# A change to a kernel

A Trainium2 kernel in raw Bass. Each change is traced through the code before it is run; then its result is given, and at the end why.

## The inputs

From the reference program:

~~~python
D_MODEL = 1024
BATCH = 1
SEQ = 512
DEPTH = 2
CTX_LEN = 256
GRID_W = 64
HEAD_DIM = 64
D_MIX = D_MODEL
GROUP_W = D_MIX // 4
Q_BLOCK = 128
ROPE_THETA = 10000.0
NORM_EPS = 1e-6
D_FF = 2816
MLA_HEADS = 4
MLA_Q_RANK = 256
MLA_KV_RANK = 128
MLA_NOPE = 64
MLA_ROPE = 32
MLA_V = 64
RWKV_HEADS = 4
RWKV_N = 64
RWKV_W_LORA = 32
RWKV_A_LORA = 32
RWKV_G_LORA = 64
RWKV_LNX_EPS = 64e-5
NA_HEADS = 4
NA_WIN_R = 8
NA_WIN_C = 16
GQA_Q_HEADS = 4
GQA_KV_HEADS = 2
MLA_COLS = MLA_Q_RANK + MLA_KV_RANK + MLA_ROPE
RWKV_COLS = 3 * GROUP_W + 2 * RWKV_W_LORA + 2 * RWKV_A_LORA + RWKV_G_LORA
NA_COLS = 3 * GROUP_W
GQA_COLS = (GQA_Q_HEADS + 2 * GQA_KV_HEADS) * HEAD_DIM
N_IN_COLS = MLA_COLS + RWKV_COLS + NA_COLS + GQA_COLS
MIX_SPLITS = [MLA_COLS, MLA_COLS + RWKV_COLS, MLA_COLS + RWKV_COLS + NA_COLS]
kernel_name = 'hybrid_parallel_group_diffusion_trunk'
~~~

The reference program's inputs, by name, type and shape:

~~~text
x: float32 [1, 512, 1024]
c: float32 [1, 1024]
ctx: float32 [1, 256, 1024]
c_ctx: float32 [1024]
w_mod: float32 [2, 1024, 9216]
b_mod: float32 [2, 9216]
norm_ffn1: float32 [2, 1024]
ffn1_w_gu: float32 [2, 1024, 5632]
ffn1_w_down: float32 [2, 2816, 1024]
norm_mix: float32 [2, 1024]
w_in: float32 [2, 1024, 2656]
w_out: float32 [2, 1024, 1024]
mla_q_norm: float32 [2, 256]
mla_kv_norm: float32 [2, 128]
mla_w_uq: float32 [2, 256, 384]
mla_w_ukv: float32 [2, 128, 512]
mla_qn: float32 [2, 96]
mla_kn: float32 [2, 96]
rwkv_shift: float32 [2, 2, 960]
rwkv_w0: float32 [2, 2, 256]
rwkv_w2: float32 [2, 2, 32, 256]
rwkv_a0: float32 [2, 2, 256]
rwkv_a2: float32 [2, 2, 32, 256]
rwkv_g2: float32 [2, 64, 256]
rwkv_k_k: float32 [2, 256]
rwkv_k_a: float32 [2, 256]
rwkv_r_k: float32 [2, 4, 64]
rwkv_lnx_g: float32 [2, 256]
rwkv_lnx_b: float32 [2, 256]
na_qn: float32 [2, 64]
na_kn: float32 [2, 64]
na_rpb: float32 [2, 4, 15, 31]
gqa_qn: float32 [2, 64]
gqa_kn: float32 [2, 64]
norm_ffn2: float32 [2, 1024]
ffn2_w_gu: float32 [2, 1024, 5632]
ffn2_w_down: float32 [2, 2816, 1024]
~~~

## The kernel

This version passes the check below. Parts that the changes do not touch are left out, as marked.

~~~python
from contextlib import ExitStack
import numpy as np
import concourse.bass as bass
from concourse import mybir
F32 = mybir.dt.float32
F32R = mybir.dt.float32r
ACT = mybir.ActivationFunctionType
ALU = mybir.AluOpType
AXX = mybir.AxisListType.X
P = 128
D_MODEL, SEQ, CTX, DEPTH, D_FF = 1024, 512, 256, 2, 2816
GRID_W, HEAD = 64, 64
# ... lines 13 to 15 left out
NTP = 784
LAT, CTXT = slice(0, SEQ), slice(SEQ, NT)
NF = D_FF // P
NFH = NF // 2
NTT = NT // P
# ... lines 21 to 24 left out
CH = 64
NCH = NT // CH
# ... lines 27 to 38 left out
CONSTS = ["ident", "ones", "ones64", "rot_g", "rot_m", "sel_kr", "ident2"]
class Signal:
    def __init__(self, sem, first=0):
        self.sem, self.base = sem, first
    def at(self, n):
        return self.base + n
    def phase_end(self, n):
        self.base += n
def build_trunk(nc, A):
    with ExitStack() as ctx:
        start = (nc.sbuf_base + 63) // 64 * 64
        R_H = start
        R_N = R_H + KD * NT * 4
        R_G = R_N + 2 * KD * NTP * 4
        R_W = R_G + 2 * NFH * NT * 4
        R_T = R_W + 6 * NFH * P * 4
        arena_size = nc.sbuf_usable_end - start
        ctx.enter_context(nc.sbuf_tensor("arena", [P, (arena_size - 64) // 4], F32))
        place = {"T": R_T}
        def at(name, shape, off, dt=F32):
            return nc.alloc_sbuf_tensor_at(name, shape, dt, offset=off)
        def tmp(name, shape, dt=F32):
            n = 4 * int(np.prod(shape[1:]))
            t = at(name, shape, place["T"], dt)
            place["T"] += (n + 31) // 32 * 32
            assert place["T"] <= start + arena_size, (name, place["T"])
            return t
        TOK = NT * 4
# ... lines 67 to 80 left out
        K_ = {n: const[:, i, :] for i, n in enumerate(CONSTS)}
# ... lines 82 to 102 left out
        ps = ctx.enter_context(nc.psum_tensor("ps", [P, 8, 512], F32))
        psf = ps[:, :, :].rearrange("p a b -> p (a b)")
# ... lines 105 to 114 left out
        def sem(name, first=0):
# ... lines 116 to 156 left out
        def split_hi(act, s, kt, use):
            act.wait_ge(raw_loaded[s].sem, 16 * use + raw_loaded[s].at(16))
            act.wait_ge(block_done[s].sem, block_done[s].at(use))
            act.activation(w_hi[s][:, 0:kt, :].rearrange("p k n -> p (k n)"), raw[s][:, 0:kt * P],
                           ACT.Copy).then_inc(hi_ready[s].sem, 1)
        def split_lo(dve, s, kt, use):
            dve.wait_ge(hi_ready[s].sem, hi_ready[s].at(use + 1))
            dve.tensor_tensor(w_lo[s][:, 0:kt, :].rearrange("p k n -> p (k n)"), raw[s][:, 0:kt * P],
                              w_hi[s][:, 0:kt, :].rearrange("p k n -> p (k n)").bitcast(F32),
                              ALU.subtract).then_inc(lo_ready[s].sem, 1)
# ... lines 167 to 171 left out
        def product(pe, s, kt, out, mov_hi, mov_lo, nt, tile_ready=None, spans=None, before=0):
            spans = spans or ([(0, 512, 0), (512, NT, 512)] if nt == NT else [(0, 512, 0)])
            for k in range(kt):
                if tile_ready is not None:
                    pe.wait_ge(tile_ready.sem, tile_ready.at(before + k + 1))
# ... lines 177 to 197 left out
        def copy_cond(act, banks):
            for w, bank in enumerate(banks):
                act.wait_ge(cond_spread.sem, cond_spread.at(w + 1))
                act.activation(cond_rows[:, w, :], psf[:, bank * 512:bank * 512 + D_MODEL],
                               ACT.Copy).then_inc(cond_copied.sem, 1)
# ... lines 203 to 208 left out
        def mod_slot(dve, l, buf, j, before, last_buf, last_uses):
            dve.wait_ge(mod_loaded[buf].sem, before * 16 + mod_loaded[buf].at(16))
# ... lines 211 to 231 left out
        def mod_finish(dve, l, bank, j0, j1, n):
            a = COLS["bmod"][0]
            for w in range(2):
                dve.tensor_tensor(mod[l][:, w, j0:j1],
                                  ps[:, bank, 2 * j0:2 * j1].rearrange("p (j w) -> p w j", w=2)[:, w, :],
                                  cols[l][:, a + j0:a + j1], ALU.add).then_inc(mod_ready.sem, 1)
# ... lines 238 to 242 left out
        def setup():
            n_setup = [0]
            with nc.Block() as block:
# ... lines 246 to 256 left out
                def _(pool):
# ... lines 258 to 261 left out
                    for k in range(1, KD - 1):
# ... lines 263 to 265 left out
                        pool.tensor_tensor(sum_sq[:, 0:NT], sum_sq[:, 0:NT], h_sq[:, :], ALU.add).then_inc(sq_summed.sem, 1)
# ... lines 267 to 277 left out
                def _(dve):
                    dve.memset(ps[:, 0:MOD_FIRST // FIRST_GROUP, :], 0.0).then_inc(mod_zeroed.sem, 1)
                    dve.wait_ge(cond_step.sem, 1)
                    dve.scalar_tensor_tensor(out=cond[:, 1, :], in0=cond[:, 0, :], scalar=1.0, in1=c_raw[:, :],
                                             op0=ALU.add, op1=ALU.mult).then_inc(cond_ready.sem, 1)
                    dve.wait_ge(cond_ready.sem, 1)
                    dve.tensor_scalar(cond[:, 2, :], cond[:, 1, :], 0.5, None, ALU.mult).then_inc(cond_ready.sem, 1)
                    for g in range(MOD_FIRST // FIRST_GROUP):
                        dve.wait_ge(mod_first_ready.sem, g + 1)
                        dve.tensor_copy(mod_row_first[:, g * 512:(g + 1) * 512], ps[:, g, :]).then_inc(mod_copied.sem, 1)
# ... lines 288 to 327 left out
        def shifts_hi(act, l, part, nt, o=0):
            act.wait_ge(moda_ready.sem, moda_ready.at(2 * o + 2))
            act.activation(hn_hi[:, :, nt:nt + 2], shifts_of(l, part), ACT.Copy).then_inc(hn_hi_ready.sem, 1)
        def shifts_lo(dve, l, part, nt, o=0):
# ... lines 332 to 335 left out
            dve.tensor_tensor(hn_lo[:, :, nt:nt + 2], shifts_of(l, part), hn_hi[:, :, nt:nt + 2].bitcast(F32),
                              ALU.subtract).then_inc(hn_lo_ready.sem, 1)
# ... lines 338 to 365 left out
        def sums_dve(dve, nt, half):
# ... lines 367 to 369 left out
            dve.tensor_tensor(sum_sq[:, 0:nt], sum_sq[:, 0:nt], h_sq[:, 0:nt], ALU.add).then_inc(sum_ready.sem, 1)
# ... lines 371 to 373 left out
        def square_residual(pool, s, tile, n, summed, first=False):
# ... lines 375 to 382 left out
            pool.tensor_tensor(sum_sq[:, 0:NT], sum_sq[:, 0:NT], h_sq[:, :], ALU.add).then_inc(sq_summed.sem, 1)
# ... lines 384 to 407 left out
        def ffn(l, which, nt, following, mod_plan=None, more=True, fresh=False, nxt=None):
# ... lines 409 to 414 left out
            with nc.Block() as block:
# ... lines 416 to 444 left out
                def _(act):
# ... lines 446 to 454 left out
                    def gate_up(i, half, last):
# ... lines 456 to 467 left out
                        act.activation(g_hi[:, bass.ds(i, 1), 0:nt].rearrange("p a t -> p (a t)"), glu[:, 0:nt],
                                       ACT.Copy).then_inc(g_hi_ready.sem, 1)
# ... lines 470 to 489 left out
                def _(dve):
# ... lines 491 to 500 left out
                    def gate_up(i, half, last):
# ... lines 502 to 508 left out
                        dve.scalar_tensor_tensor(out=tanh_g[:, 0:nt], in0=tanh_g[:, 0:nt], scalar=1.0, in1=gate[:, 0:nt],
                                                 op0=ALU.add, op1=ALU.mult).then_inc(silu_ready.sem, 1)
# ... lines 511 to 524 left out
                        dve.tensor_tensor(g_lo[:, bass.ds(i, 1), 0:nt].rearrange("p a t -> p (a t)"), glu[:, 0:nt],
                                          g_hi[:, bass.ds(i, 1), 0:nt].rearrange("p a t -> p (a t)").bitcast(F32),
                                          ALU.subtract).then_inc(g_lo_ready.sem, 1)
# ... lines 528 to 555 left out
                def _(pe):
# ... lines 557 to 570 left out
                    for half in range(2):
# ... lines 572 to 575 left out
                        def down(i, first):
                            for s in range(2):
# ... lines 578 to 581 left out
                                product(pe, s, NFH, ps_slot[s], g_hi, g_lo, nt, g_lo_ready if first and s == 0 else None,
                                        before=half * NFH)
# ... lines 584 to 689 left out
        def out_proj(l, nt, following, nxt, spread):
            pairs = KD // 2
            COND_BANKS = (4, 6)
            with nc.Block() as block:
# ... lines 694 to 703 left out
                def _(act):
                    split_hi(act, 0, KD, 0)
                    for k in range(KD):
                        act.activation(g_hi[:, k, 0:nt], mix[:, k, 0:nt], ACT.Copy).then_inc(mix_hi_ready.sem, 1)
# ... lines 708 to 720 left out
                def _(dve):
                    split_lo(dve, 0, KD, 0)
                    for k in range(KD):
                        dve.wait_ge(mix_hi_ready.sem, mix_hi_ready.at(k + 1))
                        dve.tensor_tensor(g_lo[:, k, 0:nt], mix[:, k, 0:nt], g_hi[:, k, 0:nt].bitcast(F32),
                                          ALU.subtract).then_inc(mix_lo_ready.sem, 1)
# ... lines 727 to 801 left out
        def qkv(l):
# ... lines 803 to 811 left out
            with nc.Block() as block:
# ... lines 813 to 819 left out
                def _(act):
# ... lines 821 to 840 left out
                    for gi, g in enumerate(groups):
# ... lines 842 to 846 left out
                        if gi == 0:
                            for m in range(N_PROJ):
                                act.wait_ge(proj_ready.sem, proj_ready.at(m + 1))
                                ps_proj = ps_projs[m % 2]
                                if m < 8:
                                    dst = (q_mla[m] if m < 4 else k_mla[m - 4])[0:MLA_D, :]
                                    act.activation(dst, ps_proj[0:MLA_D, :], ACT.Copy).then_inc(proj_copied.sem, 1)
                                else:
                                    act.activation(v_mla[:, 3 * (m - 8):3 * (m - 7), :].rearrange("p a b -> p (a b)"),
                                                   ps_proj, ACT.Copy).then_inc(proj_copied.sem, 1)
                            act.wait_ge(proj_copied.sem, proj_copied.at(N_PROJ))
                @block.tensor
                def _(pe):
# ... lines 860 to 866 left out
                    def sums(n):
                        tiles, rows, ones = units[n][0:3]
                        M = rows.stop
# ... lines 870 to 890 left out
                    def projections():
# ... lines 892 to 894 left out
                        for m in range(N_PROJ):
# ... lines 896 to 913 left out
                            else:
                                for j in range(3):
                                    tt = 3 * (m - 8) + j
# ... lines 917 to 940 left out
                def _(dve):
# ... lines 942 to 952 left out
                    def apply_rope(n):
# ... lines 954 to 966 left out
                        dve.tensor_tensor(tiles[0][:, LAT], rot_c[rows, r % 2, :], rot_s[rows, :],
                                          ALU.add).then_inc(roped.sem, 1)
# ... lines 969 to 987 left out
        def attention(l, nt):
# ... lines 989 to 1016 left out
            with nc.Block() as block:
# ... lines 1018 to 1065 left out
                def _(act):
                    for n in range(N + 3):
# ... lines 1068 to 1075 left out
                        if 1 <= n <= N:
# ... lines 1077 to 1081 left out
                            act.activation(probs_t[:, m % 2, k0:NT], ps_t[:, k0:NT], ACT.Copy).then_inc(probs_t_ready.sem, 1)
                        if group_end(n - 3):
# ... lines 1084 to 1086 left out
                            act.activation(mix[:, t:t + 2, qt * P:(qt + 1) * P],
                                           ps[:, 6 + m % 2, P:3 * P].rearrange("p (a b) -> p a b", b=P),
                                           ACT.Copy).then_inc(mix_ready.sem, 1)
# ... lines 1090 to 1110 left out
                def _(dve):
                    a, b = COLS["mu0"]
                    a1, b1 = COLS["mu1"]
                    dve.tensor_tensor(keep[:, :], cols[l][:, a:b], cols[l][:, a1:b1], ALU.add).then_inc(keep_ready.sem, 1)
                    dve.wait_ge(keep_ready.sem, keep_ready.at(1))
                    dve.tensor_scalar(keep[:, :], keep[:, :], -1.0, 1.0, ALU.mult, ALU.add).then_inc(keep_ready.sem, 1)
                    for n in range(N + 3):
                        if n < N:
# ... lines 1119 to 1121 left out
                            if has_bias(n):
                                b0 = (7 - 2 * qt - 1) * GRID_W
                                dve.tensor_tensor(ps_s[n % 2][:, LAT], ps_s[n % 2][:, LAT], bias[:, hd, b0:b0 + SEQ],
                                                  ALU.add).then_inc(biased.sem, 1)
# ... lines 1126 to 1130 left out
                        if 2 <= n <= N + 1:
# ... lines 1132 to 1140 left out
                            dve.tensor_scalar(o_nat[:, g % 2, hd * HEAD:(hd + 1) * HEAD], ps[:, 6 + m % 2, 0:HEAD],
                                              stats[:, 8 + m % 4:9 + m % 4], None, ALU.mult).then_inc(o_ready.sem, 1)
            for x, n in ((scores_ready, N), (biased, biases[N]), (max_ready, N), (exp_ready, N), (probs_turned, N),
                         (probs_t_ready, N), (pv_ready, N), (sum_inverted, N), (o_ready, N), (o_turned, N // 4),
                         (mix_ready, N // 4), (keep_ready, 2), (shift_step, 4 * SHIFTED)):
# ... lines 1146 to 1152 stand in the diff
        k_nat = tmp("k_nat", [P, NTT, P])
        state = tmp("state", [P, 2, CH])
        chunk_decay = tmp("chunk_decay", [P, 2, NCH])
# ... lines 1156 to 1163 stand in the diff
        a_mv = at("a_mv", [P, UNITS, P], R_G + 19 * TOK)
        b_nat = at("b_nat", [P, NTT, P], R_G + 21 * TOK)
        r_eff = at("r_eff", [P, NT], R_G)
# ... lines 1167 to 1174 stand in the diff
        f.append(tmp("f6", [P, NT]))
        y_sum = [at(f"y_sum{i}", [P, NT], R_N + (2 + i) * TOK) for i in range(2)]
        kd_sum = [at(f"kd_sum{i}", [P, NT], R_N + (KD + 2 + i) * TOK) for i in range(2)]
# ... lines 1178 to 1186 left out
        wkv_scores, wkv_masked = sem("wkv_scores"), sem("wkv_masked")
        lx_ready, lx_masked, step_ready, x_ready = sem("lx_ready"), sem("lx_masked"), sem("inv_step"), sem("x_ready")
        mv_ready, mv_copied, w_ready, w_copied = sem("mv_ready"), sem("mv_copied"), sem("w_ready"), sem("w_copied")
        chunk_ready, reff_ready, yloc_copied, trans_ready, sadd_copied = (
# ... lines 1191 to 1194 left out
        def rwkv(l, nt, following):
# ... lines 1196 to 1198 left out
            slots = [psf[:, i * 1024:i * 1024 + NT] for i in range(4)]
            GROUPS, LEVELS = 3, 6
            UG = UNITS // GROUPS
            CTX_CH = list(range(SEQ // CH, NCH))
            LAT_CH = list(range(SEQ // CH))
# ... lines 1204 to 1209 stand in the diff
                dve.wait_ge(gate_tanh.sem, gate_tanh.at(2 * r + 1))
                if r >= 1:
                    dve.wait_ge(features.sem, features.at(r))
                    dve.wait_ge(exps_out.sem, exps_out.at(5 * r))
                link(dve.tensor_scalar(f[2][:, :], f[0][:, :], 0.5, 0.5, ALU.mult, ALU.add))
                dve.tensor_tensor_scan(f[3][:, :], scan_ones[:, :], f[2][:, :], 0.0, ALU.mult,
                                       ALU.add).then_inc(gates_ready.sem, 1)
                dve.wait_ge(gate_tanh.sem, gate_tanh.at(2 * r + 2))
                link(dve.tensor_scalar(f[0][:, :], f[1][:, :], 0.5, 0.5, ALU.mult, ALU.add))
                dve.tensor_scalar(f[1][:, :], f[0][:, :], col("ka", hp), ka_rest[:, hp:hp + 1], ALU.mult,
                                  ALU.add).then_inc(gates_ready.sem, 1)
            def feature_products(eng, link, r, before_keys=None):
# ... lines 1222 to 1250 left out
            with nc.Block() as block:
                @block.sync
                def _(sp):
                    sp.dma_start(lora[:, :], A["lora"][l]).then_inc(lora_loaded.sem, 16)
                    sp.dma_start(scan_ones[:, :], A["scan"]).then_inc(scan_loaded.sem, 16)
                    sp.dma_start(masks[:, :, :, :], A["masks"]).then_inc(mix_loaded.sem, 16)
# ... lines 1257 to 1259 left out
                def _(act):
                    own = [0]
                    def link(ins):
                        own[0] += 1
                        ins.then_inc(a_step.sem, 1)
                        act.wait_ge(a_step.sem, a_step.at(own[0]))
                    link(act.activation(u[0:64, U_WA, :], u[0:64, U_WA, :], ACT.Tanh))
                    act.activation(u[0:64, U_GD, :], u[0:64, U_GD, :], ACT.Tanh, scale=0.5).then_inc(tanh_done.sem, 1)
                    def copy_mv(r):
                        act.wait_ge(mv_ready.sem, mv_ready.at(r + 1))
                        act.activation(a_mv[:, :, 64:128], slots[2].rearrange("p (a b) -> p a b", b=64),
                                       ACT.Copy).then_inc(mv_copied.sem, 1)
                    def gate_tanhs(r):
                        hp, d = ROUNDS[r]
                        for i in range(2):
                            act.wait_ge(lora_ready.sem, lora_ready.at(2 * r + i + 1))
                            c = 4 * i + 2 * d + hp
                            act.activation(f[i][:, :], slots[i], ACT.Tanh, scale=0.5,
                                           bias=half_bias[:, c:c + 1]).then_inc(gate_tanh.sem, 1)
                    def decays(r):
# ... lines 1280 to 1286 stand in the diff
                        if r == 0:
                            act.wait_ge(kk_raw.sem, kk_raw.at(4))
                        act.activation(bk[:, 0, :], through[:, :], ACT.Exp, scale=G_DECAY).then_inc(exps_out.sem, 1)
                        act.activation(bk_end[:, 0, :], rest[:, :], ACT.Exp, scale=-G_DECAY).then_inc(exps_out.sem, 1)
                        act.activation(chunk_decay[:, r % 2, :], f[3][:, CH - 1::CH], ACT.Exp,
                                       scale=-G_DECAY).then_inc(exps_out.sem, 1)
                    def copy_natural(r):
                        for i in range(4):
                            act.wait_ge(nat_turned.sem, nat_turned.at(4 * r + i + 1))
                            src = slots[2 + i % 2]
                            if i == 0:
                                dst = a_mv[:, :, 0:64]
# ... lines 1299 to 1301 left out
                            act.activation(dst, src, ACT.Copy).then_inc(nat_copied.sem, 1)
                    for hp in range(2):
                        act.wait_ge(kk_raw.sem, kk_raw.at(hp + 1))
                        act.activation(bk[:, hp, :], kk_n[:, hp, :], ACT.Square).then_inc(rsq_ready.sem, 1)
# ... lines 1306 to 1310 left out
                    for hp in range(2):
                        act.activation(bk[:, hp, :], bk[:, hp, :], ACT.Exp, scale=-0.5).then_inc(rsq_ready.sem, 1)
                    decays(0)
                    copy_natural(0)
                    for r, (hp, d) in enumerate(ROUNDS):
# ... lines 1316 to 1320 left out
                        for g in range(GROUPS):
                            gs = slice(g * UG, (g + 1) * UG)
                            act.wait_ge(w_ready.sem, w_ready.at(GROUPS * r + g + 1))
                            act.activation(neg_w[:, gs, :], ps[:, 2 + g, :].rearrange("p (a b) -> p a b", b=P),
                                           ACT.Copy, scale=-1.0).then_inc(w_copied.sem, 1)
                        act.wait_ge(chunk_ready.sem, chunk_ready.at(2 * r + 1))
# ... lines 1327 to 1333 stand in the diff
                    for hp in range(2):
                        act.wait_ge(fin_v.sem, fin_v.at(3 * hp + 1))
                        act.activation(f[1][:, :], f[0][:, :], ACT.Square).then_inc(fin_a.sem, 1)
                        act.wait_ge(fin_ps.sem, fin_ps.at(3 * hp + 3))
                        link(act.activation(f[2][:, :], slots[1], ACT.Ln, bias=small[:, EPS_LNX:EPS_LNX + 1],
# ... lines 1339 to 1341 left out
                def _(pe):
# ... lines 1343 to 1350 left out
                    def turn(r, m):
                        hp = ROUNDS[r][0]
                        i, tt = m // NTT, m % NTT
# ... lines 1354 to 1367 left out
                    for hp in range(2):
                        pe.wait_ge(rsq_ready.sem, rsq_ready.at(hp + 1))
                        for a, e in spans:
                            mm = pe.matmul(slots[2 + hp][:, a:e], K_["ones64"], bk[:, hp, a:e], start=True, stop=True)
                        mm.then_inc(sums_ready.sem, 1)
                    for m in range(4 * NTT):
                        turn(0, m)
# ... lines 1375 to 1390 stand in the diff
                            for g in range(GROUPS):
                                q = GROUPS * li + g
                                if li >= 1:
                                    pe.wait_ge(x_ready.sem, x_ready.at(X0 + q - GROUPS + 1))
                                if q >= 2:
                                    if q - 2 < GROUPS:
                                        pe.wait_ge(x_ready.sem, x_ready.at(X0 + q - 1))
                                    else:
# ... lines 1399 to 1413 stand in the diff
                                if r + 1 < len(ROUNDS):
                                    pe.wait_ge(gate_tanh.sem, gate_tanh.at(2 * (r + 1) + 2))
                                pe.wait_ge(mv_copied.sem, mv_copied.at(r + 1))
                            for g in range(GROUPS):
# ... lines 1418 to 1433 stand in the diff
                        for c in range(NCH):
                            tt, b = c // 2, c % 2
                            cc = slice(tt * CH, (tt + 1) * CH)
                            for j in range(2):
                                n = 2 * tt + j
                                pe.matmul(ps[hr(j), 2 + b, cc], neg_w[hr(b), n, 0:64], b_nat[hr(b), tt, hr(j)],
                                          start=True, stop=True)
                                pe.matmul(ps[hr(j), 4 + b, cc], b_nat[hr(b), tt, hr(j)], neg_w[hr(b), n, 64:128],
                                          start=True, stop=False)
# ... lines 1443 to 1454 stand in the diff
                            pe.wait_ge(state_ready.sem, state_ready.at(r * NCH + i + 1))
                            if i < NCH - 1:
                                for j in range(2):
                                    mm = pe.matmul(ps[hr(j), 2 + i % 2, 0:CH], trans[hr(j), c, :], state[hr(j), i % 2, :],
                                                   start=True, stop=True)
                                mm.then_inc(state_mm.sem, 1)
                            if i == 0:
                                pe.wait_ge(yloc_copied.sem, yloc_copied.at(r + 1))
                                pe.wait_ge(reff_ready.sem, reff_ready.at(r + 1))
                            for j in range(2):
                                mm = pe.matmul(slots[0][hr(j), c * CH:(c + 1) * CH], state[hr(j), i % 2, :],
# ... lines 1466 to 1491 left out
                def _(dve):
                    own = [0]
                    def link(ins):
                        own[0] += 1
                        ins.then_inc(v_step.sem, 1)
                        dve.wait_ge(v_step.sem, v_step.at(own[0]))
# ... lines 1498 to 1505 left out
                    dve.tensor_scalar(u[0:64, U_GD, :], u[0:64, U_GD, :], 0.5, 0.5, ALU.mult,
                                      ALU.add).then_inc(tanh_done.sem, 1)
                    def scale_keys():
                        for hp in range(2):
                            dve.wait_ge(rsq_ready.sem, rsq_ready.at(2 + hp + 1))
                            dve.tensor_tensor(kk_n[:, hp, :], kk_n[:, hp, :], bk[:, hp, :], ALU.mult).then_inc(kk_raw.sem, 1)
                        dve.wait_ge(kk_raw.sem, kk_raw.at(4))
                    dve.wait_ge(scan_loaded.sem, scan_loaded.at(16))
                    gates(dve, link, 0)
# ... lines 1515 to 1535 stand in the diff
                        for li in range(1, LEVELS):
                            for g in range(GROUPS):
# ... lines 1538 to 1544 stand in the diff
                            for g in range(GROUPS):
                                gs = slice(g * UG, (g + 1) * UG)
                                dve.wait_ge(step_ready.sem, step_ready.at(S0 + GROUPS * (li - 1) + g + 1))
# ... lines 1548 to 1556 stand in the diff
                        i2 = K_["ident2"][:, 0:CH].rearrange("p (a b) -> p a b", a=1).broadcast_to([P, NCH, CH])
                        cd = chunk_decay[:, r % 2, :].rearrange("p (a b) -> p a b", b=1).broadcast_to([P, NCH, CH])
                        dve.wait_ge(exps_out.sem, exps_out.at(5 * r + 5))
                        link(dve.tensor_tensor(trans[:, :, :], i2, cd, ALU.mult))
                        dve.wait_ge(chunk_ready.sem, chunk_ready.at(2 * r + 1))
                        dve.tensor_tensor(trans[:, :, :].rearrange("p (t b) c -> p t b c", b=2), by_chunk(2),
# ... lines 1563 to 1569 stand in the diff
                            dve.tensor_tensor(state[:, (i + 1) % 2, :], ps[:, 2 + i % 2, 0:CH], s_add[:, c, :],
                                              ALU.add).then_inc(state_ready.sem, 1)
                        dve.wait_ge(y_ready.sem, y_ready.at(r + 1))
                        dve.wait_ge(yloc_copied.sem, yloc_copied.at(r + 1))
                        if d == 0:
                            dve.tensor_tensor(y_sum[hp][:, :], slots[0], y_loc[:, :], ALU.add).then_inc(round_done.sem, 1)
                        else:
                            link(dve.tensor_tensor(y_loc[:, :], slots[0], y_loc[:, :], ALU.add))
                            dve.tensor_tensor(y_sum[hp][:, :], y_sum[hp][:, :], y_loc[:, :],
                                              ALU.add).then_inc(round_done.sem, 1)
                        dve.wait_ge(round_done.sem, round_done.at(r + 1))
                    for hp in range(2):
# ... lines 1582 to 1584 left out
                        dve.scalar_tensor_tensor(out=f[0][:, :], in0=slots[0], scalar=-1.0 / HEAD, in1=y_sum[hp][:, :],
                                                 op0=ALU.mult, op1=ALU.add).then_inc(fin_v.sem, 1)
# ... lines 1587 to 1595 left out
                        dve.tensor_tensor(mix[:, 2 + hp, :], f[0][:, :], slots[3], ALU.mult).then_inc(fin_v.sem, 1)
                    own_v[0] = own[0]
                @block.gpsimd
                def _(pool):
                    own = [0]
                    def link(ins):
                        own[0] += 1
                        ins.then_inc(p_step.sem, 1)
                        pool.wait_ge(p_step.sem, p_step.at(own[0]))
                    for r in range(1, len(ROUNDS)):
                        feature_products(pool, link, r)
                    own_p[0] = own[0]
            LINKS_A = 1 + 2 + 2
# ... lines 1609 to 1615 stand in the diff
                         (state_ready, 4 * NCH), (state_mm, 4 * (NCH - 1)), (y_ready, 4), (round_done, 4),
                         (fin_ps, 6), (fin_v, 6), (fin_a, 4)):
                x.phase_end(n)
# ... lines 1619 to 1660 left out
    A = {}
# ... lines 1662 to 1710 left out
def constants():
    f = np.float32
    eye = np.eye(P, dtype=f)
# ... lines 1714 to 1716 left out
        at = offset
# ... lines 1718 to 1726 left out
    ident2 = np.zeros((P, P), f)
# ... lines 1728 to 1730 left out
    A = {"consts": np.ascontiguousarray(np.stack([mats[n] for n in CONSTS], 1))}
# ... lines 1732 to 1739 left out
    def table(axes):
        c, s = [], []
        for axis, w in axes:
            hf = w // 2
            inv = (f(10000.0) ** (-np.arange(hf, dtype=f) / f(hf))).astype(f)
            ang = (pos[axis][None, :] * inv[:, None]).astype(f)
            c += [np.cos(ang)] * 2
            s += [np.sin(ang)] * 2
        return np.concatenate(c, 0).astype(f), np.concatenate(s, 0).astype(f)
    cg, sg = table([("row", 32), ("col", 32)] * 2)
    cm, sm = table([("row", 16), ("col", 16)])
# ... lines 1751 to 1765 stand in the diff
            hi_, lo_ = (i // m) % 2 == 1, (i // m) % 2 == 0
# ... lines 1767 to 1773 stand in the diff
    from concourse.bass_utils import run_bass_kernel_spmd
    arrays = layout(**{k: np.asarray(v) for k, v in inputs.items()})
    nc = bacc.Bacc("TRN2", target_bir_lowering=False, num_devices=1)
    A = {n: nc.dram_tensor(n, a.shape, mybir.dt.from_np(a.dtype), kind="ExternalInput").ap()
         for n, a in arrays.items()}
# ... lines 1779 to 1782 left out
    return np.ascontiguousarray(y.transpose(2, 1, 0)).reshape(1, SEQ, D_MODEL)
~~~

## The check

Each version is built for the chip and then run in the instruction-level simulator with its race detector on. The run must end, and the outputs must be finite and agree with the reference within bounds. A version can fail by a data race, a semaphore race, a deadlock, NaN or inf, wrong values, a read of memory that it has not written, or a refusal by the build. The simulator fills memory that was never written with NaN and refuses most reads of bytes that still belong to an earlier tile. The race detector takes semaphore waits and drains, with what follows from them, as order. Queue order serves between TensorE's matmuls and transposes, except in the row-tile case below; on another engine it does not order a compute instruction's write after an earlier compute instruction's read, whatever the distance. It also counts as data races, when nothing orders them, two engines on one PSUM bank and 32-partition quadrant, reads included; two matmuls from different row tiles of one tiling mode into one bank and quadrant; and two Pool instructions in which different Q7 cores both read or both write the same 16 partitions, the cores being counted from each operand's start partition. A wait on an engine's compute instruction covers its earlier compute instructions. Most reads of SBUF or PSUM bytes last written under another tensor's name are refused, padding included.

## Change 1, to the kernel above

~~~diff
--- before.py
+++ after.py
@@ -1146,7 +1146,7 @@
                 x.phase_end(n)
         place["T"] = T0
         N_MASK = 11
-        masks = tmp("masks", [P, 2, N_MASK, P])
+        masks = tmp("masks", [P, 2, N_MASK, CH])
         scan_ones = tmp("scan_ones", [P, NT])
         kk_n = tmp("kk_n", [P, 2, NT])
         lora = tmp("lora", [P, 512])
@@ -1156,8 +1156,8 @@
         half_bias = tmp("half_bias", [P, 8])
         ka_rest = tmp("ka_rest", [P, 2])
         UNITS = 2 * NTT
-        x_inv = at("x_inv", [P, UNITS, P], R_G)
-        xt_inv = at("xt_inv", [P, UNITS, P], R_G + 2 * TOK)
+        x_inv = at("x_inv", [P, UNITS, CH], R_G)
+        xt_inv = at("xt_inv", [P, UNITS, CH], R_G + 2 * TOK)
         ar = at("ar", [P, 3, NT], R_G + 12 * TOK)
         bk = at("bk", [P, 2, NT], R_G + 15 * TOK)
         bk_end = at("bk_end", [P, 2, NT], R_G + 17 * TOK)
@@ -1167,8 +1167,8 @@
         y_loc = at("y_loc", [P, NT], R_G + TOK)
         trans = at("trans", [P, NCH, CH], R_G + 2 * TOK)
         s_add = at("s_add", [P, NCH, CH], R_G + 3 * TOK)
-        sc = at("sc", [P, UNITS, 4, P], R_W)
-        lx = at("lx", [P, UNITS, P], R_W + 8 * TOK)
+        sc = at("sc", [P, UNITS, 4, CH], R_W)
+        lx = at("lx", [P, UNITS, CH], R_W + 8 * TOK)
         neg_w = at("neg_w", [P, UNITS, P], R_W + 8 * TOK)
         v_rw = at("v_rw", [P, NTT, P], R_W + 10 * TOK)
         f = [at(f"f{i}", [P, NT], R_N + (KD + k) * TOK) for i, k in enumerate((0, 1, 4, 5, 6, 7))]
@@ -1204,6 +1204,7 @@
             ORDER = [CTX_CH + LAT_CH, CTX_CH[::-1] + LAT_CH[::-1]]
             hr = lambda j: slice(64 * j, 64 * j + 64)
             by_chunk = lambda bank: ps[:, bank:bank + 2, 0:NTT * CH].rearrange("p b (t c) -> p t b c", c=CH)
+            chunked = lambda x: x.rearrange("p (t b c) -> p t b c", b=2, c=CH)
             spans = ((0, 512), (512, NT))
             def gates(dve, link, r):
                 hp, d = ROUNDS[r]
@@ -1280,7 +1281,7 @@
                         hp, d = ROUNDS[r]
                         before, through, rest = (f[4], f[3], f[5]) if d == 0 else (f[5], f[6], f[4])
                         if r >= 1:
-                            act.wait_ge(wkv_scores.sem, wkv_scores.at(r * UNITS))
+                            act.wait_ge(wkv_scores.sem, wkv_scores.at(r * NTT))
                         act.wait_ge(exps_in.sem, exps_in.at(r + 1))
                         act.activation(ar[:, 0, :], before[:, :], ACT.Exp, scale=-G_DECAY).then_inc(exps_out.sem, 1)
                         act.activation(ar[:, 1 + r % 2, :], through[:, :], ACT.Exp, scale=-G_DECAY).then_inc(exps_out.sem, 1)
@@ -1327,7 +1328,7 @@
                         act.activation(s_add[:, :, :].rearrange("p (t b) c -> p t b c", b=2), by_chunk(4),
                                        ACT.Copy).then_inc(sadd_copied.sem, 1)
                         act.wait_ge(chunk_ready.sem, chunk_ready.at(2 * r + 2))
-                        act.activation(y_loc[:, :], slots[0], ACT.Copy).then_inc(yloc_copied.sem, 1)
+                        act.activation(chunked(y_loc), by_chunk(0), ACT.Copy).then_inc(yloc_copied.sem, 1)
                         if r + 1 < len(ROUNDS):
                             copy_natural(r + 1)
                     act.preload_act_table_set("natural_log_exp_and_others")
@@ -1375,16 +1376,16 @@
                     for r, (hp, d) in enumerate(ROUNDS):
                         if r >= 1:
                             pe.wait_ge(round_done.sem, round_done.at(r))
-                        for n in range(UNITS):
-                            tt, j = n // 2, n % 2
-                            t = slice(tt * P, (tt + 1) * P)
-                            if n >= 4:
-                                pe.wait_ge(wkv_masked.sem, wkv_masked.at(r * UNITS + n - 3))
+                        for tt in range(NTT):
+                            if tt >= 2:
+                                pe.wait_ge(wkv_masked.sem, wkv_masked.at(r * NTT + tt - 1))
                             for i in range(2):
-                                mm = pe.matmul(ps[:, n % 4, i * 256:(i + 1) * 256], bk[hr(j), i, t],
-                                               ar[hr(j), 0:2 + r % 2:1 + r % 2, t], start=True, stop=True)
+                                for j, b in ((0, 0), (1, 1), (0, 1), (1, 0)):
+                                    c = slice(tt * P + b * CH, tt * P + (b + 1) * CH)
+                                    mm = pe.matmul(ps[hr(b), 2 * (tt % 2) + j, i * P:(i + 1) * P], bk[hr(j), i, c],
+                                                   ar[hr(j), 0:2 + r % 2:1 + r % 2, c], start=True, stop=True)
                             mm.then_inc(wkv_scores.sem, 1)
-                        pe.wait_ge(wkv_masked.sem, wkv_masked.at((r + 1) * UNITS))
+                        pe.wait_ge(wkv_masked.sem, wkv_masked.at((r + 1) * NTT))
                         pe.wait_ge(nat_copied.sem, nat_copied.at(4 * r + 4))
                         X0, M0, S0 = r * GROUPS * LEVELS, r * GROUPS * (LEVELS - 1), r * GROUPS * (LEVELS - 1)
                         for li in range(LEVELS):
@@ -1399,15 +1400,18 @@
                                         pe.wait_ge(lx_masked.sem, lx_masked.at(M0 + q - 1 - GROUPS))
                                 for i in range(UG):
                                     n = g * UG + i
-                                    mm = pe.matmul(ps[:, 6 + q % 2, i * P:(i + 1) * P], sc[:, n, 0, :],
-                                                   K_["ident"] if li == 0 else x_inv[:, n, :], start=True, stop=True)
+                                    for b in range(2):
+                                        mm = pe.matmul(ps[hr(b), 6 + q % 2, i * CH:(i + 1) * CH], sc[hr(b), n, 0, :],
+                                                       K_["ident"][hr(b), hr(b)] if li == 0 else x_inv[hr(b), n, :],
+                                                       start=True, stop=True)
                                 mm.then_inc(lx_ready.sem, 1)
                             if li == 0:
                                 if r + 1 < len(ROUNDS):
                                     low_rank(r + 1)
                                 for n in range(UNITS):
-                                    mm = pe.matmul(slots[2][:, n * 64:(n + 1) * 64], sc[:, n, 2, :],
-                                                   v_rw[:, n // 2, hr(n % 2)], start=True, stop=True)
+                                    for b in range(2):
+                                        mm = pe.matmul(slots[2][hr(b), n * CH:(n + 1) * CH], sc[hr(b), n, 2, :],
+                                                       v_rw[hr(b), n // 2, hr(n % 2)], start=True, stop=True)
                                 mm.then_inc(mv_ready.sem, 1)
                                 continue
                             if li == 1:
@@ -1418,16 +1422,20 @@
                                 pe.wait_ge(lx_masked.sem, lx_masked.at(M0 + GROUPS * (li - 1) + g + 1))
                                 for i in range(UG):
                                     n = g * UG + i
+                                    o = slice(i * CH, (i + 1) * CH)
                                     if li < LEVELS - 1:
-                                        pe.matmul(ps[:, g, i * P:(i + 1) * P], xt_inv[:, n, :], lx[:, n, :], start=True,
-                                                  stop=True)
-                                    mm = pe.matmul(ps[:, 3 + g, i * P:(i + 1) * P], lx[:, n, :], xt_inv[:, n, :],
-                                                   start=True, stop=True)
+                                        for b in range(2):
+                                            pe.matmul(ps[hr(b), g, o], xt_inv[hr(b), n, :], lx[hr(b), n, :], start=True,
+                                                      stop=True)
+                                    for b in range(2):
+                                        mm = pe.matmul(ps[hr(b), 3 + g, o], lx[hr(b), n, :], xt_inv[hr(b), n, :],
+                                                       start=True, stop=True)
                                 mm.then_inc(step_ready.sem, 1)
                         pe.wait_ge(x_ready.sem, x_ready.at(X0 + GROUPS * LEVELS))
                         for n in range(UNITS):
-                            mm = pe.matmul(psf[:, 1024 + n * P:1024 + (n + 1) * P], xt_inv[:, n, :], a_mv[:, n, :],
-                                           start=True, stop=True)
+                            for b in range(2):
+                                mm = pe.matmul(psf[hr(b), 1024 + n * P:1024 + (n + 1) * P], xt_inv[hr(b), n, :],
+                                               a_mv[hr(b), n, :], start=True, stop=True)
                             if n % UG == UG - 1:
                                 mm.then_inc(w_ready.sem, 1)
                         pe.wait_ge(w_copied.sem, w_copied.at(GROUPS * (r + 1)))
@@ -1443,12 +1451,17 @@
                                 mm = pe.matmul(ps[hr(j), 4 + b, cc], k_nat[hr(b), tt, hr(j)], v_rw[hr(b), tt, hr(j)],
                                                start=False, stop=True)
                         mm.then_inc(chunk_ready.sem, 1)
-                        for n in range(UNITS):
-                            tt, j = n // 2, n % 2
-                            t = slice(tt * P, (tt + 1) * P)
-                            pe.matmul(slots[3][hr(j), t], neg_w[:, n, 0:64], sc[:, n, 1, :], start=True, stop=True)
-                            pe.matmul(slots[0][hr(j), t], neg_w[:, n, 64:128], sc[:, n, 1, :], start=True, stop=False)
-                            mm = pe.matmul(slots[0][hr(j), t], v_rw[:, tt, hr(j)], sc[:, n, 3, :], start=False, stop=True)
+                        for c in range(NCH):
+                            tt, b = c // 2, c % 2
+                            cc = slice(tt * CH, (tt + 1) * CH)
+                            for j in range(2):
+                                n = 2 * tt + j
+                                pe.matmul(ps[hr(j), 6 + b, cc], neg_w[hr(b), n, 0:64], sc[hr(b), n, 1, :], start=True,
+                                          stop=True)
+                                pe.matmul(ps[hr(j), b, cc], neg_w[hr(b), n, 64:128], sc[hr(b), n, 1, :], start=True,
+                                          stop=False)
+                                mm = pe.matmul(ps[hr(j), b, cc], v_rw[hr(b), tt, hr(j)], sc[hr(b), n, 3, :], start=False,
+                                               stop=True)
                         mm.then_inc(chunk_ready.sem, 1)
                         pe.wait_ge(trans_ready.sem, trans_ready.at(r + 1))
                         for i, c in enumerate(ORDER[d]):
@@ -1515,21 +1528,23 @@
                     feature_products(dve, link, 0, scale_keys)
                     dve.wait_ge(mix_loaded.sem, mix_loaded.at(16))
                     for r, (hp, d) in enumerate(ROUNDS):
-                        for n in range(UNITS):
-                            dve.wait_ge(wkv_scores.sem, wkv_scores.at(r * UNITS + n + 1))
-                            dve.tensor_tensor(sc[:, n, :, :].rearrange("p a b -> p (a b)"), ps[:, n % 4, :],
-                                              masks[:, d, 0:4, :].rearrange("p a b -> p (a b)"),
-                                              ALU.mult).then_inc(wkv_masked.sem, 1)
-                        dve.wait_ge(wkv_masked.sem, wkv_masked.at((r + 1) * UNITS))
+                        for tt in range(NTT):
+                            bank = 2 * (tt % 2)
+                            dve.wait_ge(wkv_scores.sem, wkv_scores.at(r * NTT + tt + 1))
+                            dve.tensor_tensor(sc[:, 2 * tt:2 * tt + 2, :, :].rearrange("p n a b -> p n (a b)"),
+                                              ps[:, bank:bank + 2, 0:4 * CH],
+                                              masks[:, d:d + 1, 0:4, :].rearrange("p o a b -> p o (a b)").broadcast_to(
+                                                  [P, 2, 4 * CH]), ALU.mult).then_inc(wkv_masked.sem, 1)
+                        dve.wait_ge(wkv_masked.sem, wkv_masked.at((r + 1) * NTT))
                         M0, S0 = r * GROUPS * (LEVELS - 1), r * GROUPS * (LEVELS - 1)
-                        eye = K_["ident"].rearrange("p (a b) -> p a b", a=1).broadcast_to([P, UG, P])
+                        eye = K_["ident2"][:, 0:CH].rearrange("p (a b) -> p a b", a=1).broadcast_to([P, UG, CH])
                         def mask(i):
-                            return masks[:, d, i:i + 1, :].broadcast_to([P, UG, P])
+                            return masks[:, d, i:i + 1, :].broadcast_to([P, UG, CH])
                         for g in range(GROUPS):
                             gs = slice(g * UG, (g + 1) * UG)
                             dve.tensor_tensor(xt_inv[:, gs, :], sc[:, gs, 0, :], mask(5), ALU.mult)
                             dve.wait_ge(lx_ready.sem, lx_ready.at(r * GROUPS * LEVELS + g + 1))
-                            link(dve.tensor_tensor(x_inv[:, gs, :], ps[:, 6 + g % 2, :].rearrange("p (a b) -> p a b", b=P),
+                            link(dve.tensor_tensor(x_inv[:, gs, :], ps[:, 6 + g % 2, 0:UG * CH].rearrange("p (a b) -> p a b", b=CH),
                                                    mask(4), ALU.mult))
                             dve.tensor_tensor(xt_inv[:, gs, :], xt_inv[:, gs, :], eye, ALU.add)
                             dve.tensor_tensor(x_inv[:, gs, :], x_inv[:, gs, :], eye, ALU.add).then_inc(x_ready.sem, 1)
@@ -1538,7 +1553,7 @@
                                 q = GROUPS * li + g
                                 gs = slice(g * UG, (g + 1) * UG)
                                 dve.wait_ge(lx_ready.sem, lx_ready.at(r * GROUPS * LEVELS + q + 1))
-                                dve.tensor_tensor(lx[:, gs, :], ps[:, 6 + q % 2, :].rearrange("p (a b) -> p a b", b=P),
+                                dve.tensor_tensor(lx[:, gs, :], ps[:, 6 + q % 2, 0:UG * CH].rearrange("p (a b) -> p a b", b=CH),
                                                   mask(5 + li), ALU.mult).then_inc(lx_masked.sem, 1)
                             if li == 1 and r + 1 < len(ROUNDS):
                                 gates(dve, link, r + 1)
@@ -1548,9 +1563,9 @@
                                 dve.wait_ge(x_ready.sem, x_ready.at(r * GROUPS * LEVELS + GROUPS * (li - 1) + g + 1))
                                 if li < LEVELS - 1:
                                     dve.tensor_tensor(x_inv[:, gs, :], x_inv[:, gs, :],
-                                                      ps[:, g, :].rearrange("p (a b) -> p a b", b=P), ALU.subtract)
+                                                      ps[:, g, 0:UG * CH].rearrange("p (a b) -> p a b", b=CH), ALU.subtract)
                                 dve.tensor_tensor(xt_inv[:, gs, :], xt_inv[:, gs, :],
-                                                  ps[:, 3 + g, :].rearrange("p (a b) -> p a b", b=P),
+                                                  ps[:, 3 + g, 0:UG * CH].rearrange("p (a b) -> p a b", b=CH),
                                                   ALU.subtract).then_inc(x_ready.sem, 1)
                         dve.memset(state[:, 0, :], 0.0).then_inc(state_ready.sem, 1)
                         dve.wait_ge(w_ready.sem, w_ready.at(GROUPS * (r + 1)))
@@ -1563,7 +1578,7 @@
                                           trans[:, :, :].rearrange("p (t b) c -> p t b c", b=2),
                                           ALU.add).then_inc(trans_ready.sem, 1)
                         dve.wait_ge(chunk_ready.sem, chunk_ready.at(2 * r + 2))
-                        dve.tensor_tensor(r_eff[:, :], slots[3], ar[:, 1 + r % 2, :], ALU.add).then_inc(reff_ready.sem, 1)
+                        dve.tensor_tensor(chunked(r_eff), by_chunk(6), chunked(ar[:, 1 + r % 2, :]), ALU.add).then_inc(reff_ready.sem, 1)
                         dve.wait_ge(sadd_copied.sem, sadd_copied.at(r + 1))
                         for i, c in enumerate(ORDER[d][:-1]):
                             dve.wait_ge(state_mm.sem, state_mm.at(r * (NCH - 1) + i + 1))
@@ -1609,7 +1624,7 @@
             for x, n in ((lora_loaded, 16), (scan_loaded, 16), (mix_loaded, 16), (a_step, LINKS_A), (v_step, own_v[0]), (p_step, own_p[0]),
                          (tanh_done, 2), (kk_raw, 4), (rsq_ready, 4), (sums_ready, 2), (lora_ready, 8), (gate_tanh, 8),
                          (gates_ready, 8), (exps_in, 4), (exps_out, 20), (features, 4), (nat_turned, 16), (nat_copied, 16),
-                         (wkv_scores, 4 * UNITS), (wkv_masked, 4 * UNITS), (lx_ready, 4 * GROUPS * LEVELS),
+                         (wkv_scores, 4 * NTT), (wkv_masked, 4 * NTT), (lx_ready, 4 * GROUPS * LEVELS),
                          (lx_masked, 4 * GROUPS * (LEVELS - 1)), (step_ready, 4 * GROUPS * (LEVELS - 1)),
                          (x_ready, 4 * GROUPS * LEVELS), (mv_ready, 4), (mv_copied, 4), (w_ready, 4 * GROUPS), (w_copied, 4 * GROUPS),
                          (chunk_ready, 8), (reff_ready, 4), (yloc_copied, 4), (trans_ready, 4), (sadd_copied, 4),
@@ -1751,15 +1766,14 @@
     o, z = np.ones((64, SEQ), f), np.zeros((64, SEQ), f)
     pad = np.zeros((32, SEQ), f)
     A["rope"] = np.ascontiguousarray(np.stack([cg, sg, np.concatenate([o, cm, pad]), np.concatenate([z, sm, pad])], 1))
-    i = np.arange(P)
-    same = (i[:, None] // CH) == (i[None, :] // CH)
+    i = np.arange(CH)
     scan = np.ones((P, NT), f)
     scan[:, ::CH] = 0
     A["scan"] = scan
     M = []
     for d in range(2):
         before = (i[:, None] < i[None, :]) if d == 0 else (i[:, None] > i[None, :])
-        strict, incl = same & before, same & (before | (i[:, None] == i[None, :]))
+        strict, incl = before, before | (i[:, None] == i[None, :])
         lv = []
         for m in (1, 2, 4, 8, 16, 32):
             blk = (i[:, None] // (2 * m)) == (i[None, :] // (2 * m))
@@ -1767,7 +1781,7 @@
             q = blk & (hi_[:, None] & lo_[None, :] if d == 0 else lo_[:, None] & hi_[None, :])
             lv.append(q)
         M.append(np.stack([strict, incl, strict, incl, -1.0 * lv[0], -1.0 * lv[0].T] + lv[1:]))
-    A["masks"] = np.ascontiguousarray(np.stack(M).astype(f).transpose(2, 0, 1, 3))
+    A["masks"] = np.ascontiguousarray(np.tile(np.stack(M).astype(f).transpose(2, 0, 1, 3), (2, 1, 1, 1)))
     return A
 def kernel(**inputs):
     import concourse.bacc as bacc
~~~

### Trace

1. Hunks in order.
 - `masks` shrinks to `[P, 2, 11, CH]`; `x_inv`, `xt_inv`, `lx` and the last dim of `sc` shrink to 64 columns.
 - `chunked` is added.
 - The wait in `decays` becomes `r * NTT`.
 - `y_loc` is copied from `by_chunk(0)`.
 - PE scores go per token tile and chunk into banks 0 to 3, with `wkv_scores` and `wkv_masked` counted per tile.
 - The inversion, `mv` and `w` matmuls split into halves `b`.
 - The local output goes to banks 6+b and b.
 - DVE masks two banks at once; the eye becomes `ident2`; PSUM reads take 256 columns.
 - `r_eff` reads `by_chunk(6)`.
 - Phase ends become `4 * NTT`.
 - Host masks become 64 wide, tiled twice.

2. Constants: NT = 768, NTT = 6, UNITS = 12, NCH = 12, UG = 4, TOK = 3072 bytes. Host masks: the stack has 4 + 2 + 5 = 11 entries, so (2, 11, 64, 64) transposes to (64, 2, 11, 64) and tiles to (128, 2, 11, 64), the shape of the SBUF tile. `mask(5 + li)` reaches index 10. Space only shrinks.

3. Overlaps. `x_inv` holds 12*64*4 = 3072 bytes at R_G, under `r_eff`. `xt_inv` occupies TOK 2 to 3, under `trans`. `y_loc` (TOK 1) and `s_add` (TOK 3) now lie in gaps. `lx` is the first half of `neg_w`. `r_eff` is written after `chunk_ready` 2r+2, behind every PE read of `x_inv`. `trans` is written after `w_ready` 3(r+1), behind the last read of `xt_inv`. `neg_w` group 0 is written after `w_ready`, issued behind all step matmuls that read `lx`. Each reader finds its own name written first in the same round. `sc` spans 4 TOK, and its next write follows `y_ready` and `round_done`, so PE has finished with it.

4. Scores, tt = 0: (j,b) goes to `ps[hr(b), j, i*128:...]` with K rows `hr(j)`. Could two row tiles share a bank and quadrant? The bank is `2 * (tt % 2) + j`, so bank 0 gets only row tile 0 and bank 1 only row tile 1. At tt = 1 banks 2 and 3 behave likewise. At tt = 2 PE waits for `wkv_masked` r*6+1, the mask of tt = 0, before reusing banks 0 and 1. At tt = 5 it waits for r*6+4, the mask of tt = 3. DVE at tt = 0 reads banks 0 and 1 while PE writes 2 and 3. The bank handoff is closed.

5. Layout. For each i the moving operand is two slices of 64 columns, 128 in all, so the four blocks are 2i + k, filling 0:256. Every `hr(b)` half is written, hence no unwritten PSUM is read. DVE maps bank+j to `sc[:, 2*tt+j]`, matching n = 2tt + j. The mask operand is `[P, 2, 256]` with a repeated middle dim; only one tensor input is in PSUM.

6. Counts. `decays(r)` waits `wkv_scores` r*6, all scores of earlier rounds. PE and DVE wait `wkv_masked` (r+1)*6. Four rounds give 24, equal to `4 * NTT`. `feature_products` and lines 1316 to 1320 are left out; whether they count these semaphores is not visible, and nothing is concluded from them.

7. Inversion. At li = 0, `sc[hr(b), n, 0, :]` against `K_["ident"][hr(b), hr(b)]` transposes each half. Outputs sit in `hr(b)` of bank 6 + q%2, row tile b, so rows and quadrants stay paired. Columns 0:256 are all written for i = 0..3. The reuse waits at q >= 2 are unchanged. DVE adds `ident2[:, 0:CH]`, which already serves as the per-half identity in `trans`. Old off-diagonal blocks were masked to zero, so the 64-wide products are the same mathematics.

8. `mv`: n = 11 ends at column 768 of slot 2, banks 4 and 5; n = 7 ends exactly at 512. Half b uses row tile b and output `hr(b)`. Steps put g in banks 0..2 and 3..5; before them, `gate_tanh` and `mv_copied` waits cover the low-rank and `mv` readers. `w` fills bank 2+g, and its increment is on b = 1 of n = 3, 7, 11; a wait on it covers the earlier matmuls.

9. Do old accesses from another row tile linger before the local output? Bank 0, `hr(1)` last took step matmuls from row tile 1 and now takes row tile 0. PE has waited for all `x_ready`, given after DVE read those results. Bank 6, `hr(1)` last took `lx` matmuls, covered by `lx_masked`. Banks 2 and 4 change at the chunk matmuls, behind `w_copied`. Closed by semaphores, not by queue order.

10. Local output: c = 2tt+b writes `ps[hr(j), 6 + b, cc]` and `ps[hr(j), b, cc]`, K rows `hr(b)`, so bank parity equals row tile. The `start=True` in bank b is followed at once by its `start=False` partner. ACT reads banks 4, 5 and DVE 2, 3 meanwhile, disjoint from 6, 7, 0, 1.

11. `by_chunk(0)` gives p t b c over columns 0:384 of banks 0 and 1, and `chunked` places it at chunk 2t+b. c = 11 is t = 5, b = 1, columns 320:384, and lands at 704:768. The later y matmuls write banks 0 and 1 in contiguous order behind `yloc_copied`, `reff_ready`. The first state matmuls use bank 2 behind `trans_ready`, after DVE read `by_chunk(2)`. DVE's `r_eff` reads banks 6 and 7, free until later turns; PE waited for `reff_ready` before the first y.

12. Operands: three free dims, as `by_chunk(2)` already requires. `chunked(y_loc)` and `chunked(r_eff)` call `rearrange` on the tensor itself, not on a slice. The printed kernel always slices first, so this is the one unfamiliar builder call; the language's form `tensor.rearrange(...)` covers it.

13. The riskiest new accesses are the local outputs that switch row tiles in banks 0, 1, 6 and 7. They are closed by `pe.wait_ge(x_ready.sem, x_ready.at(X0 + GROUPS * LEVELS))` and the `lx_masked` waits. Small doubt remains over left-out counts and the direct `rearrange`. The forecast is a pass.

Verdict before the run: it passes the check (chance of passing: 84 in 100).

### Result

The version passed the check. It also gave the right result on a Trainium2 chip.

## Why change 1 passed

A near version failed with a data race:

~~~text
PsumBankConflict: PSUM bank conflict (core 0): DVE READ(ps) and the earlier PE WRITE(ps) both use PSUM bank 0, partitions 0-31, and nothing orders them: the earlier instruction is PE instruction #5276 and engine DVE is only synchronized with PE instructions through #5263.
Prior Instruction I-5853 :  PE Matmult out=[dt.float32@ps_set+384:[[4096, 64], [1, 128]]] in=[dt.float32@ar_116_set+256:[[2304, 64], [768, 2], [1, 64]], dt.float32@bk_117_set+1024:[[1536, 64], [1, 64]]] start_tensor_calc=True stop_tensor_calc=True tile_size=(64, 64) tile_position=(0, 0) 
[cut]
~~~

From that version to this one:

~~~diff
--- before.py
+++ after.py
@@ -1207,6 +1207,4 @@
             chunked = lambda x: x.rearrange("p (t b c) -> p t b c", b=2, c=CH)
             spans = ((0, 512), (512, NT))
-            def score_banks(tt):
-                return 2 * (tt % 2), 256 * (tt // 2 % 2)
             def gates(dve, link, r):
                 hp, d = ROUNDS[r]
@@ -1380,11 +1378,10 @@
                             pe.wait_ge(round_done.sem, round_done.at(r))
                         for tt in range(NTT):
-                            if tt >= 4:
-                                pe.wait_ge(wkv_masked.sem, wkv_masked.at(r * NTT + tt - 3))
-                            bank, o = score_banks(tt)
+                            if tt >= 2:
+                                pe.wait_ge(wkv_masked.sem, wkv_masked.at(r * NTT + tt - 1))
                             for i in range(2):
                                 for j, b in ((0, 0), (1, 1), (0, 1), (1, 0)):
                                     c = slice(tt * P + b * CH, tt * P + (b + 1) * CH)
-                                    mm = pe.matmul(ps[hr(b), bank + j, o + i * P:o + (i + 1) * P], bk[hr(j), i, c],
+                                    mm = pe.matmul(ps[hr(b), 2 * (tt % 2) + j, i * P:(i + 1) * P], bk[hr(j), i, c],
                                                    ar[hr(j), 0:2 + r % 2:1 + r % 2, c], start=True, stop=True)
                             mm.then_inc(wkv_scores.sem, 1)
@@ -1533,8 +1530,8 @@
                     for r, (hp, d) in enumerate(ROUNDS):
                         for tt in range(NTT):
-                            bank, o = score_banks(tt)
+                            bank = 2 * (tt % 2)
                             dve.wait_ge(wkv_scores.sem, wkv_scores.at(r * NTT + tt + 1))
                             dve.tensor_tensor(sc[:, 2 * tt:2 * tt + 2, :, :].rearrange("p n a b -> p n (a b)"),
-                                              ps[:, bank:bank + 2, o:o + 4 * CH],
+                                              ps[:, bank:bank + 2, 0:4 * CH],
                                               masks[:, d:d + 1, 0:4, :].rearrange("p o a b -> p o (a b)").broadcast_to(
                                                   [P, 2, 4 * CH]), ALU.mult).then_inc(wkv_masked.sem, 1)
~~~

The easiest break is the handoff of the score banks. Tile `tt` fills banks `2 * (tt % 2)` and the next one, so tile 2 returns to banks 0 and 1, which DVE reads for tile 0. The line `pe.wait_ge(wkv_masked.sem, wkv_masked.at(r * NTT + tt - 1))` under `if tt >= 2:` holds PE until the mask of tile `tt - 2` is done.

The near version waited only from `tt >= 4` and put tile 2 at column offset 256 of the same banks. Its message names a write at `ps` +384: 256 + 128, with `bk` at 768 + 256 = 1024, so tile 2, `i = 1`, `j = 0`, `b = 0`. PE #5276 is 13 after #5263, which fits eight matmuls of tile 1 and five of tile 2. The unordered DVE read is therefore likely the mask of tile 0.

Disjoint columns do not help. The deciding rule, in the message and in the Trainium skill's page on PSUM, is that two engines conflict per bank and 32-partition quadrant. By that page the near version would risk `PSUM_COLLISION` on the chip; not run.

The local outputs are safe separately: `w_ready` is preceded by the final `x_ready` wait, so the row-tile change in banks 0 and 1 follows DVE's reads.

The trace in hindsight. The forecast was right. Step 4 decided it: it recounted the waits at tiles 2 and 5 and placed DVE's read of banks 0 and 1 beside PE's writes to 2 and 3. Step 11's "free until later turns" rests on left-out lines, and step 6 leaves possible counts in `feature_products` and lines 1316 to 1320 open. Step 12's reliance on the form `tensor.rearrange(...)` was an unproven builder call; the result settles it, since the build accepted `chunked(y_loc)`. The pass also shows no harmful miscount in the left-out lines. Step 13 ranked the row-tile changes above the score banks, where the near version in fact broke.

To carry over. When a change packs several tiles' matmul outputs into PSUM banks that another engine drains, check that the reuse wait covers the last read of each bank and quadrant, even when the new columns are disjoint from those being read.
